# A change to a kernel

A Trainium2 kernel in Tile. Each change is traced through the code before it is run; then its result is given, and at the end why.

## The inputs

From the reference program:

~~~python
D_MODEL = 2048
BATCH = 1
SEQ = 256
DEPTH = 1
D_MIX = D_MODEL
LRU_WIDTH = D_MIX // 2
CONF_WIDTH = D_MIX - LRU_WIDTH
LRU_HEADS = 8
LRU_HEAD_DIM = LRU_WIDTH // LRU_HEADS
LRU_CONV_WIDTH = 4
LRU_C = 8.0
CONF_GROUPS = 8
CONF_KERNEL = 31
IN_COLS = 2 * LRU_WIDTH + 2 * CONF_WIDTH
PEER_HEADS = 8
PEER_N_KEYS = 128
PEER_N_EXPERTS = PEER_N_KEYS * PEER_N_KEYS
PEER_TOPK = 16
PEER_QUERY_DIM = 256
PEER_HALF = PEER_QUERY_DIM // 2
PEER_BLOCK = 128
N_MOD = 6
EPS = 1e-6
kernel_name = "hymba_rglru_conformer_peer_block"
_drawn_inputs = setup_inputs
def setup_inputs(seed: int = 0) -> dict:
    key = jax.random.key(seed)
    ks = jax.random.split(key, 26)
    f32 = jnp.float32
    nrm = lambda k, shape, s: jax.random.normal(k, shape, f32) * s
    gain = lambda k, n: 1.0 + 0.02 * jax.random.normal(k, (DEPTH, n), f32)
    u_a = jax.random.uniform(ks[14], (DEPTH, LRU_WIDTH), f32, 0.9, 0.999)
    s_l = u_a ** (1.0 / LRU_C)
    lru_lambda = jnp.log(s_l) - jnp.log1p(-s_l)
    return {
        "x": jax.random.normal(ks[0], (BATCH, SEQ, D_MODEL), f32),
        "c": jax.random.normal(ks[1], (BATCH, D_MODEL), f32),
        "w_mod": nrm(ks[2], (DEPTH, D_MODEL, N_MOD * D_MODEL), 0.2 * D_MODEL ** -0.5),
        "b_mod": nrm(ks[3], (DEPTH, N_MOD * D_MODEL), 0.02),
        "g_pre_mix": gain(ks[4], D_MODEL),
        "g_post_mix": gain(ks[5], D_MODEL),
        "g_pre_ffn": gain(ks[6], D_MODEL),
        "g_post_ffn": gain(ks[7], D_MODEL),
        "w_in": nrm(ks[8], (DEPTH, D_MODEL, IN_COLS), D_MODEL ** -0.5),
        "lru_conv_w": nrm(ks[9], (DEPTH, LRU_CONV_WIDTH, LRU_WIDTH), LRU_CONV_WIDTH ** -0.5),
        "lru_conv_b": nrm(ks[10], (DEPTH, LRU_WIDTH), 0.02),
        "lru_wa": nrm(ks[11], (DEPTH, LRU_HEADS, LRU_HEAD_DIM, LRU_HEAD_DIM), LRU_HEAD_DIM ** -0.5),
        "lru_ba": nrm(ks[12], (DEPTH, LRU_WIDTH), 0.02),
        "lru_wx": nrm(ks[13], (DEPTH, LRU_HEADS, LRU_HEAD_DIM, LRU_HEAD_DIM), LRU_HEAD_DIM ** -0.5),
        "lru_bx": nrm(ks[15], (DEPTH, LRU_WIDTH), 0.02),
        "lru_lambda": lru_lambda,
        "conf_dw_w": nrm(ks[16], (DEPTH, CONF_KERNEL, CONF_WIDTH), CONF_KERNEL ** -0.5),
        "conf_dw_b": nrm(ks[17], (DEPTH, CONF_WIDTH), 0.02),
        "conf_ln_g": gain(ks[18], CONF_WIDTH),
        "conf_ln_b": nrm(ks[19], (DEPTH, CONF_WIDTH), 0.02),
        "w_out": nrm(ks[20], (DEPTH, D_MIX, D_MODEL), D_MIX ** -0.5),
        "peer_wq": nrm(ks[21], (DEPTH, D_MODEL, PEER_HEADS * PEER_QUERY_DIM), D_MODEL ** -0.5),
        "peer_subkeys": nrm(ks[22], (DEPTH, PEER_HEADS, 2, PEER_N_KEYS, PEER_HALF), PEER_HALF ** -0.5),
        "peer_u": nrm(ks[23], (DEPTH, PEER_N_EXPERTS, D_MODEL), D_MODEL ** -0.5),
        "peer_v": nrm(ks[24], (DEPTH, PEER_N_EXPERTS, D_MODEL), PEER_HEADS ** -0.5),
    }
def setup_inputs(seed=0):
    import zlib
    import numpy as np
    out = dict(_drawn_inputs(seed))
    spreads = {}
    factors = {'g_pre_mix': 7.232,
     'g_post_mix': 6.913,
     'g_pre_ffn': 2.962,
     'g_post_ffn': 36.622,
     'lru_conv_b': 4.052,
     'lru_ba': 8.0,
     'lru_bx': 8.0,
     'conf_dw_b': 16.348,
     'conf_ln_g': 27.63,
     'conf_ln_b': 24.458}
    for name, (base, spread) in spreads.items():
        noise = np.random.default_rng([zlib.crc32(name.encode()), seed]).standard_normal(out[name].shape)
        drawn = base * np.exp(spread * noise) if base else spread * noise
        out[name] = __import__('jax').numpy.asarray(drawn.astype(out[name].dtype))
    for name, factor in factors.items():
        out[name] = (out[name] * factor).astype(out[name].dtype)
    return out
~~~

## The kernel

This version passes the check below. Parts that the changes do not touch are left out, as marked.

~~~python
import itertools
import numpy as np
from contextlib import ExitStack
import concourse.bass as bass
import concourse.bacc as bacc
import concourse.tile as tile
from concourse import mybir
from concourse.bass_utils import run_bass_kernel_spmd
F32 = mybir.dt.float32
F32R = mybir.dt.float32r
I32 = mybir.dt.int32
U32 = mybir.dt.uint32
BF = mybir.dt.bfloat16
AF = mybir.ActivationFunctionType
OP = mybir.AluOpType
PSUM = bass.MemoryType.PSUM
DRAM = bass.MemoryType.DRAM
T = 256
D = 2048
KT = D // 128
W = 1024
CT = W // 128
CK = 31
LK = 4
NH = 8
NK = 128
TOPK = 16
NE = NK * NK
EPS = 1e-6
HP = 120
HPV = 40
NU = 16
DMAF = 1.0
LAG = 3
DOTS = 3
SLACK = 0
UG = 2
EG = 2
COLR = 48
BURST = 1
AHEAD = 10
RB = 8
QPARTS = ((0, 6), (6, 12), (12, 16))
MANV = {mybir.EngineType.DVE}
RKB = 28
CHUNK = 4
WLAG = 5
KB = ((0, 3), (3, 6), (6, 9), (9, 12), (12, 14), (14, 16))
PRH = 1000
BST = (0,)
MIT = (1, 1, 0)
NPP = 1
NMISC = 2
GM = ("11010110", "11010110", "00111100", "10110010")
HPW = 0
VLAG = 3
KSPL = 6
TLAG = 3
XUF = 4
ORDER = 1
WO = (1, 0)
MSTEP = (1, 0)
NFIRST = 10
NACC = 5
DU = 1536
KU = DU // 128
GU = D - DU
KSL = (6, 6, 4)
DV = 1536
GV = D - DV
UPARTS = ((0, 6), (6, 12))
PCOLS = {}
# ... lines 73 to 79 left out
NPC = _n
def build(nc, tc, A, stop=None):
    ctx = ExitStack()
    pool = lambda name, bufs=1, **kw: tc.tile_pool(name=name, bufs=bufs, **kw)
    keep = ctx.enter_context(pool("keep"))
    dram = ctx.enter_context(pool("dram", space=DRAM))
    def split(h, l, src, eng=None):
        nc.scalar.activation(h, src, AF.Copy)
        (eng or nc.vector).tensor_tensor(l, src, h, op=OP.subtract)
    ident = keep.tile([128, 128], F32, name="ident")
    iot = keep.tile([128, 128], F32, name="iot")
    identr = keep.tile([128, 128], F32R, name="identr")
    ipart = keep.tile([128, 1], F32, name="ipart")
    npart = keep.tile([128, 1], F32, name="npart")
    epsc = keep.tile([128, 1], F32, name="epsc")
    sel = keep.tile([128, 1], F32, name="sel")
    g2col = keep.tile([128, KT], F32, name="g2col")
    modc = keep.tile([128, 6, KT], F32, name="modc")
    bmc = keep.tile([128, 6 * KT], F32, name="bmc")
    gpf = keep.tile([128, KT], F32, name="gpf")
    cs32 = keep.tile([128, KT, 32], F32, name="cs32")
    ei = keep.tile([128, 2, NK], I32, name="ei")
    gt = keep.tile([128, 2, NK], F32, name="gt")
    tab = keep.tile([128, 1], F32, name="tab")
    actg = keep.tile([128, 2, NK], F32, name="actg")
# ... lines 105 to 113 left out
    x1t = dram.tile([128, KT, T], F32, name="x1t")
    x1d = dram.tile([2, 128, D], F32, name="x1d")
    cold = dram.tile([2, 128, NK], BF, name="cold")
    g2d = dram.tile([KT, 128], F32, name="g2d")
    R = ctx.enter_context(pool("rf")).tile([128, RKB * 256], F32, name="R")
    slots = ctx.enter_context(pool("rh"))
    def slot(tag, kb, dt=F32):
        return slots.tile([128, kb * 256], dt, tag=tag, name=f"s{tag}")
    def view(v, shape, dt):
        if dt != F32 and dt != F32R:
            v = v.bitcast(dt)
        if len(shape) == 2:
            v = v.rearrange("p (a b) -> p a b", b=shape[1])
        elif len(shape) == 3:
            v = v.rearrange("p (a b c) -> p a b c", b=shape[1], c=shape[2])
        return v
    class Area:
        def __init__(self, a, b, of=None):
            self.at, self.end, self.of = int(a * 256), int(b * 256), R if of is None else of
        def t(self, *shape, dt=F32):
            n = int(np.prod(shape)) * mybir.dt.size(dt) // 4
            v = self.of[:, self.at:self.at + n]
            self.at += n
            assert self.at <= self.end, (self.at / 256, self.end / 256)
            return view(v, shape, dt)
        def ring(self, n, *shape, dt=F32):
            return Ring([self.t(*shape, dt=dt) for _ in range(n)])
    class Ring:
        def __init__(self, aps):
            self.aps = aps
            self.n = 0
        def __call__(self):
            self.n += 1
            return self.aps[(self.n - 1) % len(self.aps)]
    kc = lambda v: v.rearrange("p (k c) -> p k c", c=128)
    hp = [[slot(f"{x}{i}", n, F32R).rearrange("p (k t) -> p k t", t=T) for i, n in enumerate(KSL)] for x in "hl"]
    hcol = lambda x, k: hp[x][min(k // KSL[0], 2)][:, k - KSL[0] * min(k // KSL[0], 2), :]
    hH = lambda k: hcol(0, k)
    hL = lambda k: hcol(1, k)
    p1 = ExitStack()
    p1p = p1.enter_context(pool("p1"))
    PF = Area(0, 76, p1p.tile([128, 76 * 256], F32, name="PF"))
    PR = Area(0, 52, p1p.tile([128, 52 * 256], F32R, name="PR"))
    sb = Area(0, 12, slot("b", 12, F32R))
    wring = PF.ring(3, 4, 512)
    fring = PF.ring(4, KT // 2, 128)
    Hring = Ring([PR.t(8, 128) for i in range(3)] + [sb.t(8, 128)])
    Lring = Ring([PR.t(8, 128) for i in range(2)] + [sb.t(8, 128) for i in range(2)])
    yH, yL = PR.t(KT, T), PR.t(KT, T)
    xT = PF.t(KT, T)
    xn = yT = PF.t(KT, T)
    zc = yT[:, CT:, :]
    spare = [[v[:, a:a + 4, :].rearrange("p a b -> p (a b)").rearrange("p (k c) -> p k c", c=128) for a in at]
             for v, at in ((yH, (8, 12)), (yL, (8, 12)))]
    zrow = PF.t(512, dt=BF)[:1]
    nc.gpsimd.memset(zrow, 0.0)
    ar = Area(0, RKB)
    prm = ar.t(NPC)
    onesD = ar.t(128)
    onesW = ar.t(128)
    csil, a1, g1, a2 = (ar.t(KT) for _ in range(4))
    sp4 = ar.t(CT)
    spt = [ar.t(CT) for _ in range(5)]
    tr_ = lambda n, *sh: ar.ring(n, *sh)
    modsR = tr_(1, 512)
    sqR, rsR = tr_(2, T), tr_(2, T)
    wdw = ar.t(CK * CT)
    hba = ar.t(2, CT)
    mx = ar.t(T)
    xlR, sgR, lwR, rR, giR = (tr_(2, T) for _ in range(5))
    omR, rcR, avR = (Ring([PF.t(T)]), Ring([PF.t(T)]), Ring([PF.t(T)]))
    xpR = tr_(2, T + LK - 1)
    zR = tr_(3, T + CK - 1)
    zs = ar.t(T)
    psA = ExitStack()
    pp = psA.enter_context(pool("pp", NPP, space=PSUM))
    pacc = psA.enter_context(pool("pacc", NACC, space=PSUM))
    pmisc = psA.enter_context(pool("pmisc", NMISC, space=PSUM))
    with tc.high_priority(offset=PRH):
        nc.sync.dma_start(prm, A["prm"])
    def col(name, i=None):
        a, b = PCOLS[name]
        return prm[:, a:b] if i is None else prm[:, a + i:a + i + 1]
    nc.vector.memset(onesD, 1.0 / D)
    nc.vector.memset(onesW, 1.0 / W)
# ... lines 199 to 206 left out
    misc = lambda: pmisc.tile([128, 512], F32, name="misc")
    accum = lambda: pacc.tile([128, T], F32, name="acc")
    pick = lambda v: v.rearrange("p (j q) -> p j q", q=4)
    def modchunk(m, j):
        ps = pp.tile([128, 512], F32, name="modps")
        for a in range(4):
            t = wring()
            with tc.high_priority(offset=HP):
                nc.sync.dma_start(t, wm[a * 512:a * 512 + 512, m * D + j * 512:m * D + j * 512 + 512]
                                 .rearrange("(g p) n -> p g n", p=128))
            for g in range(4):
                nc.tensor.matmul(ps[32 * g:32 * g + 32, :], cs32[:, 4 * a + g, :], t[:, g, :], start=a == 0, stop=a == 3,
                                 tile_position=(0, 32 * g))
            if a < 3:
                yield
        s = modsR()
        nc.scalar.activation(s, ps, AF.Copy)
        tp = misc()
        for q in range(4):
            nc.tensor.matmul(tp[:, q:q + 1], s[:, 128 * q:128 * q + 128], sel, start=True, stop=True)
        nc.vector.tensor_tensor(modc[:, m, 4 * j:4 * j + 4], tp[:, :4], bmc[:, m * KT + 4 * j:m * KT + 4 * j + 4],
                                op=OP.add)
        yield
    def modfull(m, new, misc, ring, st, n, dma, k0=0, k1=KT):
        ps = new()
        for a in range(0, D, n):
            for k in range(k0, k1):
                t = ring()
                with tc.high_priority(offset=HP):
                    dma.dma_start(t.rearrange("p (g c) -> p g c", g=4),
                                  wm[k * 128:(k + 1) * 128, m * D:m * D + D]
                                  .rearrange("p (g c) -> p g c", g=4)[:, :, a // 4:(a + n) // 4])
                for g in range(4):
                    nc.tensor.matmul(ps[32 * g:32 * g + 32, a // 4:(a + n) // 4], cs32[:, k, :],
                                     t[:, g * n // 4:(g + 1) * n // 4], start=k == k0, stop=k == k1 - 1,
                                     tile_position=(0, 32 * g))
                if k < k1 - 1 or a + n < D:
                    yield
        s = st()
        nc.scalar.activation(s, ps, AF.Copy)
        tp = misc()
        for q in range(4):
            nc.tensor.transpose(tp[:, 128 * q:128 * q + 128], s[:, 128 * q:128 * q + 128], ident)
        nc.vector.tensor_tensor(pick(modc[:, m, :]), tp.rearrange("p (q j r) -> p j q r", q=4, r=32)[:, :, :, 0],
                                pick(bmc[:, m * KT:m * KT + KT] if k0 == 0 else modc[:, m, :]), op=OP.add)
        yield
    def inv_rms(ms):
        r = rsR()
        nc.scalar.activation(r, ms, AF.Sqrt, bias=epsc)
        nc.vector.reciprocal(r, r)
        return r
    def meansq(src, ones, n):
        ps = misc()
        for k in range(n):
            sq = sqR()
            nc.scalar.activation(sq, src(k), AF.Square)
            nc.tensor.matmul(ps[:, :T], ones, sq, start=k == 0, stop=k == n - 1)
        return ps[:, :T]
    for q in range(4):
        with tc.high_priority(offset=PRH):
            nc.sync.dma_start(xT[:, 4 * q:4 * q + 4, :], A["xT"][:, 4 * q:4 * q + 4, :])
    ms = meansq(lambda k: xT[:, k, :], onesD, KT)
    nc.scalar.activation(mx, ms, AF.Copy)
    rstd = inv_rms(ms)
    for q in range(4):
# ... lines 272 to 291 left out
    def hchunk(j):
        sl = slice(4 * j, 4 * j + 4)
        nc.vector.scalar_tensor_tensor(a1[:, sl], modc[:, 1, sl], 1.0, col("g_pre_mix")[:, sl], op0=OP.add, op1=OP.mult)
        for k in range(4 * j, 4 * j + 4):
            nc.vector.tensor_scalar(xn[:, k, :], xn[:, k, :], a1[:, k:k + 1], modc[:, 0, k:k + 1], op0=OP.mult, op1=OP.add)
            split(hH(k), hL(k), xn[:, k, :])
    KH = KT // 2
    def slab(ps, src, k0, k1, rh, rl, first, last):
        n = k1 - k0
        w, h, l = (x()[:, :n, :] for x in (fring, Hring, Lring))
        with tc.high_priority(offset=HP):
            nc.sync.dma_start(w, src[:, k0:k1, :])
            split(h, l, w)
        for k in range(k0, k1):
            nc.tensor.matmul(ps, h[:, k - k0, :], rh(k), start=first and k == k0, stop=False)
            nc.tensor.matmul(ps, h[:, k - k0, :], rl(k), start=False, stop=False)
        for k in range(k0, k1):
            nc.tensor.matmul(ps, l[:, k - k0, :], rh(k), start=False, stop=last and k == k1 - 1)
    def slab32(ps, src, k0, k1, rhs, first, last):
        w = fring()[:, :k1 - k0, :]
        with tc.high_priority(offset=HP):
            nc.sync.dma_start(w, src[:, k0:k1, :])
        for k in range(k0, k1):
            nc.tensor.matmul(ps, w[:, k - k0, :], rhs(k), start=first and k == k0, stop=last and k == k1 - 1)
    mring = lambda: wring().rearrange("p a b -> p (a b)")
    mods = itertools.chain(*(modfull(m, lambda: pp.tile([128, 512], F32, name="modps"), misc, mring, modsR, D, nc.sync)
                             for m in (2, 4, 3)))
    def modstep(n=1):
        for _ in range(n):
            next(mods, None)
    begun = {}
    def begin(j, i):
        ct = (3, 2, 0, 1)[i % 4] * CT + i // 4
        if j == 0:
            if i % 2 == 0:
                begun[ct] = pacc.tile([128, 512], F32, name="acc")
                nc.tensor.matmul(begun[ct], zrow[:, :128], zrow, start=True, stop=False)
            else:
                begun[ct] = begun[ct - CT if i % 4 == 3 else ct + CT]
        slab(begun[ct][:, i % 2 * T:i % 2 * T + T], A["w_in"][ct], 4 * j, 4 * j + 4, hH, hL, False, j == 3 and i % 2 == 1)
# ... lines 332 to 342 left out
        r.aps = r.aps + more
# ... lines 344 to 347 left out
    def proj(ct):
        if ct in begun:
            i = ct // CT % 2
            return begun.pop(ct)[:, (1 - i if ct >= 2 * CT else i) * T:][:, :T]
        ps = accum()
        for a in range(2):
            if a:
                slab(ps, A["w_in"][ct], KH, KT, hH, hL, False, True)
            else:
                slab32(ps, A["w_in"][ct], 0, KH, lambda k: xn[:, k, :], True, False)
            modstep(next(mcount))
        return ps
# ... lines 360 to 393 left out
        ps = misc()
# ... lines 395 to 415 left out
    def confln():
        ps = misc()
        nc.tensor.matmul(ps[:, :T], onesW, zs, start=True, stop=True)
        mu = rsR()
        nc.scalar.activation(mu, ps[:, :T], AF.Copy)
        for c in range(CT):
            nc.vector.tensor_tensor(zc[:, c, :], zc[:, c, :], mu, op=OP.subtract)
        rs = inv_rms(meansq(lambda k: zc[:, k, :], onesW, CT))
        for c in range(CT):
            nc.vector.tensor_tensor(zc[:, c, :], zc[:, c, :], rs, op=OP.mult)
            nc.scalar.activation(zc[:, c, :], zc[:, c, :], AF.Silu, bias=col("conf_ln_b", c), scale=col("conf_ln_g", c))
            split(yH[:, CT + c, :], yL[:, CT + c, :], zc[:, c, :])
# ... lines 428 to 440 left out
        r.aps = [v for v in r.aps if not any(v is w for w in more)]
# ... lines 442 to 444 left out
    sums = [xlR(), xlR(), omR()]
    prR = Ring([rcR(), avR()])
    last = []
    GO = 4
# ... lines 449 to 468 left out
    for i, ps in enumerate((pst[0][:, :T], pst[1][:, :T], pst[1][:, T:])):
        nc.tensor.matmul(ps, onesD, sums[i], start=True, stop=False)
        nc.tensor.matmul(ps, onesD, last[i], start=False, stop=True)
    mod2 = modfull(5, lambda: pp.tile([128, 512], F32, name="modps"), misc,
                   lambda: wring().rearrange("p a b -> p (a b)"), modsR, D, nc.sync, 0, KSPL)
    bc = lambda v, n: v[:, None, :].to_broadcast([128, n, T])
    def addy(a, b):
        s = (slice(None), slice(a, b))
        nc.vector.tensor_tensor(yT[s], yT[s], bc(ry, b - a), op=OP.mult)
        nc.vector.tensor_tensor(xT[s], yT[s], xT[s], op=OP.add)
    def norm(a, b):
        s = (slice(None), slice(a, b))
        i = min(a // KSL[0], 2)
        p = (slice(None), slice(a - i * KSL[0], b - i * KSL[0]))
        nc.vector.tensor_tensor(yT[s], xT[s], bc(rx, b - a), op=OP.mult)
        for k in range(a, b):
            nc.scalar.activation(yT[:, k, :], yT[:, k, :], AF.Identity, scale=a2[:, k:k + 1], bias=modc[:, 3, k:k + 1])
        nc.scalar.activation(hp[0][i][p], yT[s], AF.Copy)
    def low(a, b):
        s = (slice(None), slice(a, b))
        i = min(a // KSL[0], 2)
        p = (slice(None), slice(a - i * KSL[0], b - i * KSL[0]))
        nc.vector.tensor_tensor(hp[1][i][p], yT[s], hp[0][i][p], op=OP.subtract)
# ... lines 492 to 529 left out
    HB = (GU + 511) // 512
    ph2 = psB.enter_context(pool("ph2", space=PSUM))
    pacc = psB.enter_context(pool("paccB", 5 - HB, space=PSUM))
    pmisc = psB.enter_context(pool("pmiscB", 1, space=PSUM))
    h2n = ph2.tile([128, 2, 512 * HB], F32, name="h2n")
# ... lines 535 to 538 left out
    S = ctx.enter_context(pool("sp")).tile([128, NK // RB, T, RB], F32, name="S")
    Sf = S.rearrange("p b t r -> p (b t r)")
    def srow(r):
        return S[:, r // RB, :, r % RB]
    def flat(a, n):
        return Sf[:, a * T:(a + n) * T]
    def rows(a, n):
        return flat(a, n).rearrange("p (a b) -> p a b", b=T)
    UW = UPARTS[0][1]
    ua = Area(0, RKB - 9)
    sb = Area(0, 12, slot("b", 12, F32R))
    uHr = sb.ring(2, UW, 128)
    uLr = sb.ring(2, UW, 128)
# ... lines 552 to 556 left out
    jkR = ua.ring(2, 60)
    csR, piR, pfR, exR, nmR = (ua.ring(2, TOPK, dt=d) for d in (F32, U32, F32, F32, F32))
    tk1 = ua.at / 256
    ufR = Area(RKB - 9, RKB).ring(3, UW * 128)
    guS = [ua.t(GU) for _ in range(int((ua.end - ua.at) // GU))]
    sub = kc(flat(0, 8))
    qring = Ring([rows(8, 2), rows(10, 2)])
    nc.sync.dma_start(sub, A["sub"])
    units = []
    ef = actg
    dve = lambda n, ap=0, w=1.0: 69 + n * w / 0.96 + 61 * ap
    def topk(h, tt, s0):
        v, ix = vR(), ixR()
        for step in range(5):
            for a in range(2):
# ... lines 572 to 577 left out
                elif step == 3:
                    nc.vector.max(v[:, a, 8:16], s0[:, a, :])
                else:
                    nc.vector.max_index(ix[:, a, 8:16], v[:, a, 8:16], s0[:, a, :])
                yield dve(NK)
        xf = xfR()
        nc.scalar.activation(xf[:, 0, :], ix[:, 0, :], AF.Copy, scale=float(NK))
        nc.scalar.activation(xf[:, 1, :], ix[:, 1, :], AF.Copy)
        cd, ce = cdR(), ceR()
        for o, src in ((cd, v), (ce, xf)):
            nc.scalar.activation(o[:, 0:16], src[:, 1, :], AF.Identity, bias=src[:, 0, 0:1])
            nc.vector.tensor_tensor(o[:, 16:40].rearrange("p (i j) -> p i j", j=8),
                                    src[:, 0, 1:4, None].to_broadcast([128, 3, 8]),
                                    src[:, 1:2, 0:8].to_broadcast([128, 3, 8]), op=OP.add)
            nc.vector.tensor_tensor(o[:, 40:52].rearrange("p (i j) -> p i j", j=3),
                                    src[:, 0, 4:8, None].to_broadcast([128, 4, 3]),
                                    src[:, 1:2, 0:3].to_broadcast([128, 4, 3]), op=OP.add)
            nc.scalar.activation(o[:, 52:60], src[:, 0, 8:16], AF.Identity, bias=src[:, 1, 0:1])
            yield 2 * dve(24)
        cs, pi, pf = csR(), piR(), pfR()
        nc.vector.max(cs[:, 0:8], cd)
        yield dve(60)
        nc.vector.max_index(pi[:, 0:8], cs[:, 0:8], cd)
        yield dve(60)
        nc.vector.match_replace(cd, cs[:, 0:8], cd, -3.0e38)
        yield dve(60)
        nc.vector.max(cs[:, 8:16], cd)
        yield dve(60)
        nc.vector.max_index(pi[:, 8:16], cs[:, 8:16], cd)
        yield dve(60)
        nc.scalar.activation(pf, pi, AF.Copy)
        nm, ex = nmR(), exR()
        o = h * TOPK
        nc.scalar.activation(nm[:, 0:1], cs[:, 0:1], AF.Copy, scale=-1.0)
        nc.scalar.activation(ex, cs, AF.Exp, bias=nm[:, 0:1], accum_out=nm[:, 1:2])
        yield 0
        for k in range(TOPK):
            nc.vector.scalar_tensor_tensor(jkR(), iot[:, :60], pf[:, k:k + 1], ce, op0=OP.is_equal, op1=OP.mult,
                                           accum_out=ef[:, tt, o + k:o + k + 1])
            if k % 2:
                yield 2 * dve(60, 1)
        nc.vector.reciprocal(nm[:, 2:3], nm[:, 1:2])
        nc.scalar.activation(gt[:, tt, o:o + TOPK], ex, AF.Copy, scale=nm[:, 2:3])
        units.extend((tt, o + k) for k in range(TOPK))
        yield dve(8)
    asked = [False]
    tops, free, dots, gone, lent, late = [], list(guS), [], [], {}, []
    clock = [0, 0.0, 0.0]
    def whole(tt, s_):
        nc.vector.tensor_copy(ei[:, tt, s_:s_ + EG], ef[:, tt, s_:s_ + EG])
        clock[1] -= dve(EG)
    def gathers():
        while free and units and clock[2] > 0:
            clock[2] -= GU * 512 / 360
            g = free.pop(0)
            tt, s_ = units.pop(0)
            if s_ % EG == 0 and not asked[0]:
                whole(tt, s_)
            nc.gpsimd.indirect_dma_start(out=g, out_offset=None, in_=A["ug"],
                                         in_offset=bass.IndirectOffsetOnAxis(ap=ei[:, tt, s_:s_ + 1], axis=0))
            dots.append((g, tt, s_, clock[0]))
    def dot():
        g, tt, s_, _ = dots.pop(0)
        nc.vector.scalar_tensor_tensor(gjR(), g, 1.0, h2n[:, tt, :GU], op0=OP.mult, op1=OP.mult,
                                       accum_out=actg[:, tt, s_:s_ + 1])
        if not any(g is x for x in gone):
            free.append(g)
        return dve(GU)
    def retire(r):
        for at in [x for x in lent if r <= x - x % RB < r + AHEAD]:
            g = lent.pop(at)
            gone.append(g)
            free[:] = [f for f in free if f is not g]
            late.append((at - at % RB, g))
        for x in [x for x in late if x[0] <= r]:
            late.remove(x)
            while any(d[0] is x[1] for d in dots):
                dot()
    def lend(at):
        lent[at] = flat(at, UG)[:, :GU]
        free.append(lent[at])
    def fill(ns, load, pe):
        clock[0] += 1
        clock[1] += ns
        clock[2] = min(clock[2] + (pe - load) * DMAF, BURST * GU * 512 / 360)
        gathers()
        while clock[1] > 0:
            if tops and tops[0][0] + TLAG <= clock[0] and (clock[0] % DOTS or not (dots and dots[0][3] + LAG <= clock[0])):
                t = tops.pop(0)
                try:
                    clock[1] -= next(t[1])
                    tops.insert(min(1, len(tops)), t)
                except StopIteration:
                    gathers()
            elif dots and dots[0][3] + LAG <= clock[0]:
                clock[1] -= dot()
                gathers()
            else:
                clock[1] = 0.0
    def finish():
        for t in tops.pop(0)[1]:
            clock[1] -= t
        gathers()
    def piece(ps, src, k0, k1, end, late=False):
        n = (k1 - k0) * 128
        w = kc(ufR()[:, :n])
        uh, ul = uHr(), uLr()
        with tc.high_priority(offset=HP):
            nc.sync.dma_start(w, src[:, k0:k1, :])
            split(uh[:, :k1 - k0], ul[:, :k1 - k0], w)
        for k in range(k0, k1):
            nc.tensor.matmul(ps, uh[:, k - k0, :], hH(k), start=k == 0, stop=False)
            if not late:
                nc.tensor.matmul(ps, uh[:, k - k0, :], hL(k), start=False, stop=False)
        for k in range(k0, k1):
            nc.tensor.matmul(ps, ul[:, k - k0, :], hH(k), start=False, stop=k == end - 1)
        for k in range(k0, k1 if late else k0):
            nc.tensor.matmul(ps, uh[:, k - k0, :], hL(k), start=False, stop=False)
    def room(k0, k1):
        n = (k1 - k0) * 128
        fill((k1 - k0) * 327 - dve(n) + SLACK, n * 512 / 360, (k1 - k0) * 327)
    urows = list(range(NK // 2, NK)) + list(range(NK // 2))
    state = {}
    def upiece():
        if "parts" not in state or not state["parts"]:
            state["r"] = r = urows.pop(0)
            state["parts"] = list(UPARTS)
            state["ps"] = accum()
            retire(r)
            if r == 60 - 3 * XUF - 4:
                ufR.aps = [v for v in ufR.aps if not any(v is w for w in more)] + last
        r, ps = state["r"], state["ps"]
        k0, k1 = state["parts"].pop(0)
        piece(ps, A["ud"][r], k0, k1, KU)
        if k1 == KU:
            nc.scalar.activation(srow(r), ps, AF.Copy)
        room(k0, k1)
    for at in list(range(12, 60 - 3 * XUF - UG, UG)) + list(range(102, 129 - UG, UG)):
        lend(at)
    more = [flat(60 - 3 * i - 3, 3) for i in range(XUF)]
    with tc.manual_schedule(engines={mybir.EngineType.DVE}):
        for h in range(NH):
            if h != 1:
                n = 4 if h == 0 else 2
                cols = [accum() for _ in range(n)]
                for k0, k1 in QPARTS:
                    for a in range(n):
                        piece(cols[a], A["wq"][2 * h + a], k0, k1, KT, h == 0 and k0 == 0)
                        room(k0, k1)
                qss = [qring() for _ in range(n // 2)]
                for a in range(n):
                    nc.scalar.activation(qss[a // 2][:, a % 2, :], cols[a], AF.Copy)
            qs = qss.pop(0)
            if h == 0:
                nc.scalar.activation(tab, qs[:, 0, :1], AF.Exp, scale=0.0)
            if h == 0:
                ufR.aps = ufR.aps + more
            for tt in range(2):
                ps = misc()
                for a in range(2):
                    nc.tensor.matmul(ps[:, 128 * a:128 * a + 128], qs[:, a, tt * 128:tt * 128 + 128],
                                     sub[:, 2 * h + a, :], start=True, stop=True)
                while len(tops) >= 2:
                    finish()
                sc = scR()
                nc.scalar.activation(sc, ps[:, :256].rearrange("p (a b) -> p a b", a=2), AF.Copy)
                tops.append((clock[0], topk(h, tt, sc)))
            for _ in range(NU):
                upiece()
        while tops:
            upiece()
    e2 = ei.rearrange("p a b -> p (a b)")
    ci, c16 = flat(60, 1).bitcast(I32), flat(61, 1).bitcast(BF)[:, :2 * NK]
    def columns():
        for tt, s_ in units:
            if s_ % EG == 0:
                whole(tt, s_)
        nc.vector.tensor_scalar(ci, e2, NK - 1, None, op0=OP.bitwise_and)
        nc.vector.tensor_copy(c16, ci)
        for tt in range(2):
            nc.sync.dma_start(cold[tt], c16[:, tt * 128:tt * 128 + 128])
    xa = Area(tk0, tk1)
    last = xa.ring(int(xa.end - xa.at) // (UW * 128), UW * 128).aps
    with tc.manual_schedule(engines={mybir.EngineType.DVE}):
        while urows or state["parts"]:
            if not asked[0] and (not units or urows[:1] == [COLR]):
                columns()
                asked[0] = True
            upiece()
        while dots or units:
            clock[2] = 1e9
            gathers()
            dot()
    ta = Area(10, 16)
    trs = [ta.t(4, 128) for _ in range(2)]
    ra = Area(16, 19)
    ri, rf, cf = ra.t(2 * NK, dt=I32), ra.t(2 * NK), ra.t(2 * NK)
    nc.vector.tensor_scalar(ri, e2, 7, None, op0=OP.logical_shift_right)
    nc.vector.tensor_copy(rf, ri)
    nc.vector.tensor_scalar(ri, e2, NK - 1, None, op0=OP.bitwise_and)
    nc.vector.tensor_copy(cf, ri)
    for tt in range(2):
        sl = slice(tt * 128, tt * 128 + 128)
        for a, b, srcs in ((0, 3, (rf[:, sl], cf[:, sl], gt[:, tt, :])), (3, 4, (actg[:, tt, :],))):
            ps = misc()
            for i, src in enumerate(srcs):
                nc.tensor.transpose(ps[:, 128 * i:128 * i + 128], src, ident)
            nc.scalar.activation(trs[tt][:, a:b, :], ps[:, :128 * (b - a)].rearrange("p (a b) -> p a b", b=128), AF.Copy)
    nc.scalar.activation(tab, gt[:, 1, NK - 1:], AF.Gelu_apprx_tanh)
    psB.close()
    psM = ExitStack()
    pm = psM.enter_context(pool("pm", space=PSUM))
    pp = psM.enter_context(pool("ppM", space=PSUM))
    pG = psM.enter_context(pool("pG", 3, space=PSUM))
    pW = psM.enter_context(pool("pW", 3, space=PSUM))
    va = Area(0, 10)
    wn = va.t(2, NK)
    og = va.t(2, GV)
    jk2 = va.t(128, dt=BF)
    ss = [va.t(4) for _ in range(2)]
    AtR = Area(0, 4, slot("l2", 4)).ring(8, 128)
    xa = Area(10, RKB)
    vfR = Ring([xa.t(DV) for _ in range(3)][::-1])
    BtR = Area(0, 6, slot("h0", 6)).ring(3, 4, 128)
    ba = Area(0, 6, slot("h1", 6))
    wts = [[ba.t(128) for _ in range(3)] for tt in range(2)]
    TG = 4
    rawR = Ring(ta.ring(2, TG, NK, dt=BF).aps + ba.ring(3, TG, NK, dt=BF).aps)
    cbR = Ring(Area(0, 4, slot("h2", 4, F32R)).ring(2, TG, NK).aps + Area(0, 12, slot("b", 12, F32R)).ring(6, TG, NK).aps)
    la = [Area(0, 6, slot(x, 6)) for x in ("l0", "l1")]
    mr = Ring([x.t(1024) for x in la])
    xiR = Ring([x.t(4, 128) for x in la])
    xoR = Ring([og[:, i, :] for i in range(2)])
    def turn():
        for tt in range(2):
            for q in range(0, KT, 4):
                xi, xo = xiR(), xoR()
                nc.sync.dma_start(xi, x1t[:, q:q + 4, tt * 128:tt * 128 + 128])
                ps = pm.tile([128, 512], F32, name="pm")
                for i in range(4):
                    nc.tensor.transpose(ps[:, 128 * i:128 * i + 128], xi[:, i, :], ident)
                nc.scalar.activation(xo, ps, AF.Copy)
                nc.sync.dma_start(x1d[tt, :, 128 * q:128 * q + 512], xo)
                yield
    turns = turn()
    mst = va.t(512)
    mods = modfull(5, lambda: pp.tile([128, 512], F32, name="modps"), lambda: pm.tile([128, 512], F32, name="pm"), mr,
                   lambda: mst, 1024, nc.sync, KSPL)
    NG = 2 * NK // TG
    cbs, Gs = {}, {}
    at = lambda g: (g * TG // NK, g * TG % NK)
    def onehot(g):
        tt, c0 = at(g)
        raw, cb = rawR(), cbR()
        cbs[g] = cb
        nc.sync.dma_start(raw, cold[tt, c0:c0 + TG, :].rearrange("t s -> (t s)")[None, :]
                          .to_broadcast([128, TG * NK]).rearrange("p (t s) -> p t s", t=TG))
        nc.scalar.activation(cb, raw, AF.Abs, bias=npart)
        nc.scalar.activation(cb, cb.bitcast(F32), AF.Relu, scale=-1.0, bias=1.0)
    def scores(g):
        cb = cbs.pop(g)
        G = pG.tile([128, TG, 128], F32, name="G")
        Gs[g] = G
        for i in range(TG):
            nc.tensor.matmul(G[:, i, :].rearrange("p (b r) -> p b r", r=RB), cb[:, i, :].bitcast(F32),
                             S[:, :, TG * g + i, :], start=True, stop=True)
    def choose(g, i):
        tt, c0 = at(g)
        tl = c0 + i
        nc.vector.scalar_tensor_tensor(jk2, iot, trs[tt][:, 0, tl:tl + 1], Gs[g][:, i, :], op0=OP.is_equal, op1=OP.mult,
                                       accum_out=wts[tt][0][:, tl:tl + 1])
    def gated(g, last):
        tt, c1 = at(g)
        tr, (aT, ge, wT) = trs[tt], wts[tt]
        sl = slice(c1 + TG - CHUNK * TG, c1 + TG)
        if last:
            nc.vector.tensor_tensor(wT[:, sl], ge[:, sl], tr[:, 2, sl], op=OP.mult)
        else:
            nc.vector.tensor_tensor(aT[:, sl], aT[:, sl], tr[:, 3, sl], op=OP.add)
            nc.scalar.activation(ge[:, sl], aT[:, sl], AF.Gelu_apprx_tanh)
    Wps = {}
    def sides(g):
        tt, b = at(g)
        Bt = BtR()
        Wps[g] = Bt, pW.tile([128, TG, 128], F32, name="W")
        for i in range(TG):
            eng = nc.vector if g >= NG - WLAG + 1 and i % 2 else nc.gpsimd
            eng.tensor_scalar(Bt[:, i, :], iot, trs[tt][:, 1, b + i:b + i + 1], None, op0=OP.is_equal)
    def weigh(g, i):
        tt, b = at(g)
        At, (Bt, Wp) = AtR(), Wps[g]
        nc.vector.tensor_scalar(At, iot, trs[tt][:, 0, b + i:b + i + 1], wts[tt][2][:, b + i:b + i + 1], op0=OP.is_equal,
                                op1=OP.mult)
        nc.tensor.matmul(Wp[:, i, :], Bt[:, i, :], At, start=True, stop=True)
    def put(g):
        Wp = Wps.pop(g)[1]
        nc.scalar.activation(S[:, :, TG * g:TG * g + TG, :], Wp.rearrange("p t (b r) -> p b t r", r=RB), AF.Copy)
    for g in range(3):
        onehot(g)
    with tc.manual_schedule(engines={mybir.EngineType.DVE, mybir.EngineType.PE}):
        scores(0)
        for n in range(NG + WLAG):
# ... lines 880 to 883 left out
            if n >= WLAG:
                sides(n - WLAG)
            for i in range(TG):
                if n < NG:
                    choose(n, i)
                if n >= WLAG:
                    weigh(n - WLAG, i)
            if n >= WLAG:
                put(n - WLAG)
            if n % CHUNK == CHUNK - 1 and n < NG:
                gated(n, False)
            if n % CHUNK == 0 and 0 < n <= NG:
                gated(n - 1, True)
            if n >= 5 and n % 5 < 2:
                next(mods, None)
            if n % 7 == 6:
                next(turns, None)
        for tt in range(2):
            ps = pm.tile([128, 512], F32, name="pm")
            nc.tensor.transpose(ps[:, :128], wts[tt][2], ident)
            nc.vector.tensor_copy(wn[:, tt, :], ps[:, :128])
    for _ in mods:
        pass
    nc.vector.tensor_tensor(g2col, modc[:, 5, :], gpf, op=OP.mult)
    ps = pm.tile([128, 512], F32, name="pm")
    nc.tensor.transpose(ps[:KT, :128], g2col, ident)
    nc.scalar.activation(mst[:KT, :128], ps[:KT, :128], AF.Copy)
    nc.sync.dma_start(g2d, mst[:KT, :128])
    psM.close()
    vctx = ExitStack()
    pm = vctx.enter_context(pool("pmV", space=PSUM))
    out = [[vctx.enter_context(pool(f"po{i}{n}", space=PSUM)).tile([128, 512], F32, name=f"o{i}{n}")
            for n in range(DV // 512)] for i in range(2)]
    units = [(tt, s_) for tt in range(2) for s_ in range(NK)]
    sb = Area(0, 12, slot("b", 12, F32R))
    vHr = Ring([slot("l0", 6, F32R), sb.t(DV), slot("h0", 6, F32R)])
    vLr = Ring([slot("l1", 6, F32R), slot("h1", 6, F32R)])
    WR = sb.ring(3, 2, T)
    def wsplit(r, a=0, b=T):
        ww = WR() if a == 0 else wlast.pop(0)
        if b < T:
            wlast.append(ww)
        with tc.high_priority(offset=HPV):
            split(ww[:, 0, a:b], ww[:, 1, a:b], srow(r)[:, a:b])
        return ww[:, 0, :], ww[:, 1, :]
    wlast = []
    gvs, asked = [v for x in ("h2", "l2") for v in Area(0, 4, slot(x, 4)).ring(2, GV).aps], []
    def vgather():
        tt, s_ = units.pop(0)
        g = gvs.pop(0)
        nc.gpsimd.indirect_dma_start(out=g, out_offset=None, in_=A["vg"],
                                     in_offset=bass.IndirectOffsetOnAxis(ap=ei[:, tt, s_:s_ + 1], axis=0))
        asked.append((g, tt, s_))
    def vadd():
        g, tt, s_ = asked.pop(0)
        if s_ == 0:
            nc.vector.tensor_scalar(og[:, tt, :], g, wn[:, tt, s_:s_ + 1], None, op0=OP.mult)
        else:
            nc.vector.scalar_tensor_tensor(og[:, tt, :], g, wn[:, tt, s_:s_ + 1], og[:, tt, :], op0=OP.mult, op1=OP.add)
        gvs.append(g)
    g2r = flat(16, 8)
    x1 = [flat(24 + 8 * tt, 8) for tt in range(2)]
    def vload(r, eng=None):
        v, vh, vl = vfR(), vHr(), vLr()
        with tc.high_priority(offset=HPV):
            nc.sync.dma_start(v, A["vd"][r])
            split(vh, vl, v, eng)
        return vh, vl
    def vmul(r, w, v, tts=(0, 1), ns=range(DV // 512)):
        (wh, wl), (vh, vl) = w, v
        for a, b in ((wh, vh), (wl, vh), (wh, vl)):
            for tt in tts:
                for n in ns:
                    nc.tensor.matmul(out[tt][n], a[:, tt * 128:tt * 128 + 128],
                                     b[:, 512 * n:512 * n + 512], start=r == 0 and a is wh and b is vh,
                                     stop=r == NK - 1 and b is vl)
    vs = [vload(r) for r in range(2)]
    with tc.high_priority(offset=HPW):
        ws = [wsplit(r, 0, 128) for r in range(2)]
        for r in range(2):
            vmul(r, ws[r], vs[r], (0,))
    with tc.manual_schedule(engines=MANV):
        for r in range(2):
            wsplit(r, 128)
        wnext = wsplit(2)
        for r in range(NK):
            if r < 2:
                vmul(r, ws[r], vs[r], (1,))
            else:
                v, w = vload(r), wnext
                if r < NK - 1:
                    wnext = wsplit(r + 1)
                if r < NK - 2:
                    vmul(r, w, v)
                else:
                    vs[r - NK], ws[r - NK] = v, w
                if r == NK - 1:
                    for tt in range(2):
                        for n in range(DV // 512):
                            for i in range(2):
                                vmul(r - 1 + i, ws[i], vs[i], (tt,), (n,))
            if r == 48:
                nc.sync.dma_start(g2r, g2d.rearrange("k c -> (k c)")[None, :].to_broadcast([128, D]))
                for tt in range(2):
                    nc.sync.dma_start(x1[tt], x1d[tt])
            if r == 8:
                nc.scalar.activation(tab, w[0][:, :1].bitcast(F32), AF.Sqrt, scale=0.0, bias=epsc)
            if r % RB == RB - 1 and r < 16:
                gvs.extend(flat(r - RB + 1 + i, 2)[:, :GV] for i in range(0, RB, 2))
            for _ in range(0 if r < VLAG else 3 if r < 3 * VLAG else 2):
                if asked:
                    vadd()
            while gvs and units and r < NK - 1:
                vgather()
    assert not units and not asked
    with tc.manual_schedule(engines=MANV):
        for tt in range(2):
            y = flat(48 + 8 * tt, 8)
            s = ss[tt]
            nc.scalar.activation(y[:, DV:], og[:, tt, :], AF.Square, accum_out=s[:, 3:4])
            for n in range(3):
                c = slice(512 * n, 512 * n + 512)
# ... lines 1006 to 1010 left out
            for n in (3, 0, 1, 2):
                c = slice(512 * n, 512 * n + 512)
                src = out[tt][n] if c.stop <= DV else og[:, tt, :]
                add = nc.vector.tensor_tensor if tt and n < 3 else nc.gpsimd.tensor_tensor
                if tt and n == 3:
                    nc.scalar.activation(y[:, c], src, AF.Copy, scale=s[:, 3:4])
                    nc.gpsimd.tensor_tensor(y[:, c], y[:, c], g2r[:, c], op=OP.mult)
                else:
                    nc.vector.scalar_tensor_tensor(y[:, c], src, s[:, 3:4], g2r[:, c], op0=OP.mult, op1=OP.mult)
                add(y[:, c], y[:, c], x1[tt][:, c], op=OP.add)
                nc.sync.dma_start(A["out"][tt * 128:tt * 128 + 128, c], y[:, c])
    vctx.close()
    ctx.close()
def arrays(i):
    c_ = np.ascontiguousarray
    def cols(v):
        return v.reshape(-1, 128).T
    def slabs(w):
        n = w.shape[1] // 128
        return c_(w.reshape(w.shape[0] // 128, 128, n, 128).transpose(2, 1, 0, 3))
    prm = np.concatenate([cols(i[n][0]) if i[n][0].ndim == 1 else cols(i[n][0].reshape(-1)) for n in PCOLS], axis=1)
    return {
        "prm": c_(prm),
# ... lines 1034 to 1039 left out
        "sub": c_(i["peer_subkeys"][0].reshape(2 * NH, NK, 128).transpose(2, 0, 1)),
        "ud": c_(i["peer_u"][0][:, :DU].reshape(NK, NK, KU, 128).transpose(0, 3, 2, 1)),
        "ug": c_(i["peer_u"][0][:, DU:]),
        "vd": c_(i["peer_v"][0][:, :DV].reshape(NK, NK, DV)),
        "vg": c_(i["peer_v"][0][:, DV:]),
    }
def kernel(**inputs):
    arrs = arrays({k: np.asarray(v) for k, v in inputs.items()})
    nc = bacc.Bacc("TRN2", target_bir_lowering=False, num_devices=1)
    A = {k: nc.dram_tensor(f"in_{k}_dram", v.shape, F32, kind="ExternalInput").ap() for k, v in arrs.items()}
    A["out"] = nc.dram_tensor("out_0_dram", (T, D), F32, kind="ExternalOutput").ap()
    with tile.TileContext(nc) as tc:
        build(nc, tc, A)
    res = run_bass_kernel_spmd(nc, [{f"in_{k}_dram": v for k, v in arrs.items()}], core_ids=[0])
    return np.asarray(res.results[0]["out_0_dram"]).reshape(1, T, D)
~~~

## The check

Each version is built for the chip and then run in the instruction-level simulator with its race detector on. The run must end, and the outputs must be finite and agree with the reference within bounds. A version can fail by a data race, a semaphore race, a deadlock, NaN or inf, wrong values, a read of memory that it has not written, or a refusal by the build. The simulator fills memory that was never written with NaN and refuses most reads of bytes that still belong to an earlier tile. Tile gives a tile its slot at its first write; tiles of one tag take their slots in the order in which the code first writes them, while other ready work may be reordered; a deadlock over slots is found when the kernel is built. The race detector takes semaphore waits and drains, with what follows from them, as order. Queue order serves between TensorE's matmuls and transposes, except in the row-tile case below; on another engine it does not order a compute instruction's write after an earlier compute instruction's read, whatever the distance. It also counts as data races, when nothing orders them, two engines on one PSUM bank and 32-partition quadrant, reads included; two matmuls from different row tiles of one tiling mode into one bank and quadrant; and two Pool instructions in which different Q7 cores both read or both write the same 16 partitions, the cores being counted from each operand's start partition. A wait on an engine's compute instruction covers its earlier compute instructions. Most reads of SBUF or PSUM bytes last written under another tensor's name are refused, padding included.

## Change 1, to the kernel above

~~~diff
--- before.py
+++ after.py
@@ -146,10 +146,12 @@
             self.n += 1
             return self.aps[(self.n - 1) % len(self.aps)]
     kc = lambda v: v.rearrange("p (k c) -> p k c", c=128)
-    hp = [[slot(f"{x}{i}", n, F32R).rearrange("p (k t) -> p k t", t=T) for i, n in enumerate(KSL)] for x in "hl"]
+    hb = [slot(f"c{i}", 2 * n, F32R).rearrange("p (k a t) -> p k a t", a=2, t=T) for i, n in enumerate(KSL)]
+    hp = [[v[:, :, a, :] for v in hb] for a in range(2)]
     hcol = lambda x, k: hp[x][min(k // KSL[0], 2)][:, k - KSL[0] * min(k // KSL[0], 2), :]
     hH = lambda k: hcol(0, k)
     hL = lambda k: hcol(1, k)
+    hHL = lambda k: hb[min(k // KSL[0], 2)][:, k - KSL[0] * min(k // KSL[0], 2)].rearrange("p a t -> p (a t)")
     p1 = ExitStack()
     p1p = p1.enter_context(pool("p1"))
     PF = Area(0, 76, p1p.tile([128, 76 * 256], F32, name="PF"))
@@ -678,6 +680,17 @@
         for t in tops.pop(0)[1]:
             clock[1] -= t
         gathers()
+    def pair(ps, src, k0, k1, end):
+        n = (k1 - k0) * 128
+        w = kc(ufR()[:, :n])
+        uh, ul = uHr(), uLr()
+        with tc.high_priority(offset=HP):
+            nc.sync.dma_start(w, src[:, k0:k1, :])
+            split(uh[:, :k1 - k0], ul[:, :k1 - k0], w)
+        for k in range(k0, k1):
+            nc.tensor.matmul(ps, uh[:, k - k0, :], hHL(k), start=k == 0, stop=False)
+        for k in range(k0, k1):
+            nc.tensor.matmul(ps[:, :T], ul[:, k - k0, :], hH(k), start=False, stop=k == end - 1)
     def piece(ps, src, k0, k1, end, late=False):
         n = (k1 - k0) * 128
         w = kc(ufR()[:, :n])
@@ -698,20 +711,34 @@
         fill((k1 - k0) * 327 - dve(n) + SLACK, n * 512 / 360, (k1 - k0) * 327)
     urows = list(range(NK // 2, NK)) + list(range(NK // 2))
     state = {}
+    sums = []
+    accum2 = lambda: pacc.tile([128, 2 * T], F32, name="acc")
+    def halves():
+        r, ps = sums.pop(0)
+        nc.scalar.activation(srow(r), ps[:, :T], AF.Copy)
+        nc.vector.tensor_tensor(srow(r), ps[:, T:], srow(r), op=OP.add)
+        clock[1] -= dve(T)
     def upiece():
         if "parts" not in state or not state["parts"]:
             state["r"] = r = urows.pop(0)
             state["parts"] = list(UPARTS)
-            state["ps"] = accum()
+            state["ps"] = accum() if r >= NK // 2 else accum2()
             retire(r)
             if r == 60 - 3 * XUF - 4:
                 ufR.aps = [v for v in ufR.aps if not any(v is w for w in more)] + last
         r, ps = state["r"], state["ps"]
         k0, k1 = state["parts"].pop(0)
-        piece(ps, A["ud"][r], k0, k1, KU)
-        if k1 == KU:
-            nc.scalar.activation(srow(r), ps, AF.Copy)
+        if r >= NK // 2:
+            piece(ps, A["ud"][r], k0, k1, KU)
+            if k1 == KU:
+                nc.scalar.activation(srow(r), ps, AF.Copy)
+        else:
+            pair(ps, A["ud"][r], k0, k1, KU)
+            if k1 == KU:
+                sums.append((r, ps))
         room(k0, k1)
+        while len(sums) > 1 or sums and not urows and not state["parts"]:
+            halves()
     for at in list(range(12, 60 - 3 * XUF - UG, UG)) + list(range(102, 129 - UG, UG)):
         lend(at)
     more = [flat(60 - 3 * i - 3, 3) for i in range(XUF)]
@@ -795,16 +822,17 @@
     og = va.t(2, GV)
     jk2 = va.t(128, dt=BF)
     ss = [va.t(4) for _ in range(2)]
-    AtR = Area(0, 4, slot("l2", 4)).ring(8, 128)
+    c0, c1, c2 = (slot(f"c{i}", 2 * n) for i, n in enumerate(KSL))
+    AtR = Area(0, 4, c2).ring(8, 128)
     xa = Area(10, RKB)
     vfR = Ring([xa.t(DV) for _ in range(3)][::-1])
-    BtR = Area(0, 6, slot("h0", 6)).ring(3, 4, 128)
-    ba = Area(0, 6, slot("h1", 6))
+    BtR = Area(0, 6, c0).ring(3, 4, 128)
+    ba = Area(6, 12, c0)
     wts = [[ba.t(128) for _ in range(3)] for tt in range(2)]
     TG = 4
     rawR = Ring(ta.ring(2, TG, NK, dt=BF).aps + ba.ring(3, TG, NK, dt=BF).aps)
-    cbR = Ring(Area(0, 4, slot("h2", 4, F32R)).ring(2, TG, NK).aps + Area(0, 12, slot("b", 12, F32R)).ring(6, TG, NK).aps)
-    la = [Area(0, 6, slot(x, 6)) for x in ("l0", "l1")]
+    cbR = Ring(Area(4, 8, c2).ring(2, TG, NK).aps + Area(0, 12, slot("b", 12, F32R)).ring(6, TG, NK).aps)
+    la = [Area(a, a + 6, c1) for a in (0, 6)]
     mr = Ring([x.t(1024) for x in la])
     xiR = Ring([x.t(4, 128) for x in la])
     xoR = Ring([og[:, i, :] for i in range(2)])
@@ -916,8 +944,9 @@
             for n in range(DV // 512)] for i in range(2)]
     units = [(tt, s_) for tt in range(2) for s_ in range(NK)]
     sb = Area(0, 12, slot("b", 12, F32R))
-    vHr = Ring([slot("l0", 6, F32R), sb.t(DV), slot("h0", 6, F32R)])
-    vLr = Ring([slot("l1", 6, F32R), slot("h1", 6, F32R)])
+    c1, c0 = (Area(0, 12, slot(x, 12, F32R)) for x in ("c1", "c0"))
+    vHr = Ring([c1.t(DV), sb.t(DV), c0.t(DV)])
+    vLr = Ring([c1.t(DV), c0.t(DV)])
     WR = sb.ring(3, 2, T)
     def wsplit(r, a=0, b=T):
         ww = WR() if a == 0 else wlast.pop(0)
@@ -927,7 +956,7 @@
             split(ww[:, 0, a:b], ww[:, 1, a:b], srow(r)[:, a:b])
         return ww[:, 0, :], ww[:, 1, :]
     wlast = []
-    gvs, asked = [v for x in ("h2", "l2") for v in Area(0, 4, slot(x, 4)).ring(2, GV).aps], []
+    gvs, asked = Area(0, 8, slot("c2", 8)).ring(4, GV).aps, []
     def vgather():
         tt, s_ = units.pop(0)
         g = gvs.pop(0)
~~~

### Trace

1. The hunks, in order.
 - hp/hb: tags h0..h2 and l0..l2 become c0, c1, c2 of 2n KiB each, with high and low interleaved per k. `hHL(k)` is new.
 - `pair`: 512-column matmuls into one PSUM tile.
 - `sums`, `accum2`, `halves`, `upiece`: rows below 64 use pairs, and a DVE add forms the row in S.
 - Middle phase: AtR, BtR, wts, rawR, cbR and `la` move into c0..c2.
 - Last phase: vHr and vLr move into c1 and c0, and gvs into c2.

2. Layout of hb. KSL is (6, 6, 4). `slot(f"c{i}", 2 * n, F32R)` has 2n·256 words, and "(k a t)" with a=2, t=256 needs n·512, which is equal. `hp[a][i]` is `v[:, :, a, :]`, shape [128, n, 256] with k step 512. hcol(1, 7) gives i=1, local k=1, a=1, words 768..1023. `hHL(7)` is words 512..1023, contiguous, high first. For k=15, min(15//6, 2)=2 and local k=3, words 1536..2047 of 2048. `norm` and `low` index with (slice, slice), which still selects 256-word runs. All steps stay inside a partition row, and each word is written through hp on the same tile before hHL reads it. Space is 12+12+8+12 KiB against 6+6+4+6+6+4+12, both 44 KiB.

3. Does `pair` compute the same sum? UPARTS is (0,6), (6,12) and KU=12. First trip: k=0 has `start=k == 0` on 512 columns, clearing the bank and overwriting it all with uh·hH in columns 0..255 and uh·hL in 256..511. k=1..5 add. Then `ps[:, :T]` gets ul·hH for k=0..5. Second trip: k=6..11 add likewise, with no second start. The last, k=11, has stop on the left half only. The total is uh·hH+ul·hH on the left and uh·hL on the right: the three products of `piece`. The left matmuls find bits already set, so they accumulate.

4. The right half never receives stop=True and is then read. The PSUM page of the Trainium skill states that setting `last_mm` has no observable effect, and that a synchronised mid-group read is allowed. Completeness of the right half instead rests on the wait for its last writer, k=11 of the first loop, which Tile's tracking of `ps[:, T:]` supplies. By that page, the missing stop costs nothing on the chip.

5. Operand legality. The moving operand is 512 F32R elements and the output is 512 fp32, one 2 KiB bank; the TensorE limit is 512. `halves` first does an ACT copy PSUM to SBUF. Then `nc.vector.tensor_tensor(srow(r), ps[:, T:], srow(r), op=OP.add)` has one PSUM input and one SBUF input, output in SBUF. A VectorE instruction may take one PSUM tensor input, so this is legal. In-place use has identical source and destination patterns, element for element.

6. Could ACT and DVE meet in one bank? Both read the tile of row r. The DVE add reads srow(r), which the ACT copy writes, so a semaphore orders DVE after ACT's completion. PE goes on to another tile, hence another bank, since accum2 tiles are padded to one bank. Reuse of the slot waits for both readers. No collision.

7. PSUM slots. GU=512, HB=1, so paccB has 4 slots, h2n takes 2 banks, pmiscB 1: seven. `accum2` shares name "acc" and one bank per tile. Rows run 64..127, then 0..63. The head loop makes 8·16=128 upieces, two per row, thus exactly rows 64..127; wq columns never coexist with pairs. For row 0: sums=[(0)], length 1, nothing emitted. After row 1, `halves` emits row 0. While row 2 runs, tiles 1 and 2 are held. Row r takes the slot of r-4, whose add was emitted after row r-3. DVE order in the manual block is program order, and the splits ahead of that add wait on no later piece. The slots form no cycle.

8. Last trip: row 63, second part leaves urows and parts empty; sums holds 62 and 63. The `while` emits 62 by length, then 63 by `not urows and not state["parts"]`. Nothing is lost. At urows empty but one part left, the second clause is false, as intended.

9. Is S overlaid when the later add lands? Lent regions of a block are drained by `retire(r)` before row r's matmuls. `more` covers flat 48..59 and leaves the ring at r=44. c16 in flat(61,1) is read by DMA before row 56 overwrites it. Delaying the writes by a row only moves them later, and Tile orders the overlaps on S. The add reads bytes that ACT has just written under S.

10. `sums` also named the phase-one list. Its printed use, `sums[i]` in the onesD matmuls, executes before rebinding. `c0` and `c1` inside onehot, choose and gated are local.

11. Middle areas. c0: BtR 3·512 words = 6 KiB in 0..6; ba 6..12 holds 6·128 words (3 KiB) and three bf16 buffers of 1 KiB. c2: AtR 8·128 words = 4 KiB, cbR 2·512 words in 4..8. c1: 1024+512 words per half, 6 KiB. All are disjoint. Two cb buffers are now F32 instead of F32R; the values are 0 or 1, and both consumers use `bitcast(F32)`, so numbers and legality hold.

12. Merged lifetimes. New c0 waits for all readers of hb[0], the phase-two matmuls last, which precede it. The third c1 waits for mods and turns: eight turn yields, nine calls at n=6..62, and `for _ in mods` drains. The third c0 waits for Bt, raw and wts, all finished by the wn transposes before `vload(1)` writes its low half. Nothing in the second generation waits on the third.

13. Last areas: c1 and c0 each give two DV=1536-word views, 12 KiB, F32R retained since `of` is F32R. gvs is 4·512 words, 8 KiB, each filled by a gather before `vadd`. Lines left out near the hp setup could hold other uses of the tags; no verdict is drawn from them.

14. Weighing: no certain or possible fault remains. The riskiest new access is the DVE add reading `ps[:, T:]` beside ACT on one bank; it closes by srow(r), written by the ACT copy and read by the add. A pass is forecast.

Verdict before the run: it passes the check (chance of passing: 86 in 100).

### Result

The version passed the check. It also gave the right result on a Trainium2 chip.

## Why change 1 passed

A near version read memory that it had not written, or went out of bounds:

~~~text
RuntimeError: Attempt to read data for sbuf tensor S_3832 (id: 29) accessed memory that's potentially conflicting with
  - PF_102 (line 157, 
~~~

From that version to this one:

~~~diff
--- before.py
+++ after.py
@@ -738,5 +738,5 @@
                 sums.append((r, ps))
         room(k0, k1)
-        if len(sums) > 1 or sums and not urows and not state["parts"]:
+        while len(sums) > 1 or sums and not urows and not state["parts"]:
             halves()
     for at in list(range(12, 60 - 3 * XUF - UG, UG)) + list(range(102, 129 - UG, UG)):
~~~

It most easily breaks at the last row. Rows below 64 are stored one row late: `sums.append((r, ps))` queues row r, and `halves` writes `srow(r)` only once another row is queued or no part is left. After row 62 the list is [62]. Row 63's second part makes it [62, 63], with `urows` and `state["parts"]` empty, and no further `upiece` call comes.

`while len(sums) > 1 or sums and not urows and not state["parts"]:` then emits 62 by its first clause and 63 by its second, so every row of S is written before `scores` reads `S[:, :, TG * g + i, :]`.

With `if`, only 62 leaves the list and row 63 is never written by its ACT copy and DVE add. The message fits: a read of `S_3832` met memory "potentially conflicting with" `PF_102`, a first-phase tile. The reading instruction is not printed; likely it is a `scores` matmul. The rule, that most reads of bytes last written under another tensor's name are refused, comes from the check's description.

The paired sum holds too. Columns 0..255 get uh·hH and ul·hH, columns 256..511 get uh·hL. The add takes one PSUM input, as the PSUM page allows, and waits for the ACT copy through `srow(r)`, which also keeps the two engines apart in the bank.

The trace in hindsight. The forecast was right. Step 8 decided it: the last trip leaves 62 and 63, and the test must be made again after the first `halves`; the near version, which had both clauses under an `if`, bears this out.

Step 11 is false in "the values are 0 or 1": a cb buffer first holds the `AF.Abs` result, which can exceed 1, and holds 0 or 1 only after the `AF.Relu` line. The `AF.Abs` result is a whole number up to 127 and the consumers still bitcast to F32, so nothing changes.

The pass settles the merged c0..c2 lifetimes and the four-slot reuse of step 7; the chip run gave the right result too. Step 13 left open unprinted uses of the old tags; the pass shows none that fails.

To carry over. When a change delays each row's store until the next row is queued, run the last trip by hand and check that the flush empties the list, since two entries can be pending there.
